# A change to a kernel

A Trainium2 kernel in Tile. Each change is traced through the code before it is run; then its result is given, and at the end why.

## The inputs

From the reference program:

~~~python
D_MODEL = 1024
BATCH = 1
SEQ = 512
DEPTH = 1
CHUNK = 64
Q_BLOCK = 128
GLA_HEADS = 4
GLA_DK = 64
GLA_DV = 128
GLA_LOWRANK = 16
GLA_TAU = 16.0
FOX_HEADS = 8
FOX_HD = 64
D_FF = 2816
CONV_W = 3
EPS = 1e-6
GLA_WIDTH = GLA_HEADS * GLA_DV
FOX_WIDTH = FOX_HEADS * FOX_HD
IN_SPLITS = (GLA_HEADS * GLA_DK, GLA_HEADS * GLA_DK, GLA_WIDTH, GLA_WIDTH, GLA_LOWRANK,
             FOX_WIDTH, FOX_WIDTH, FOX_WIDTH, FOX_HEADS, D_MODEL, D_MODEL)
IN_COLS = sum(IN_SPLITS)
IN_OFFSETS = tuple(int(v) for v in np.cumsum(IN_SPLITS)[:-1])
kernel_name = 'hybrid_gla_fox_convffn_block'
_drawn_inputs = setup_inputs
def setup_inputs(seed: int = 0) -> dict:
    key = jax.random.key(seed)
    ks = jax.random.split(key, 20)
    L = DEPTH
    nrm = jax.random.normal
    return {
        'x': nrm(ks[0], (BATCH, SEQ, D_MODEL), jnp.float32),
        'norm_mix_g': 1.0 + 0.02 * nrm(ks[1], (L, D_MODEL), jnp.float32),
        'w_in': nrm(ks[2], (L, D_MODEL, IN_COLS), jnp.float32) * D_MODEL ** -0.5,
        'gla_alpha_w2': nrm(ks[3], (L, GLA_LOWRANK, GLA_HEADS * GLA_DK), jnp.float32) * GLA_LOWRANK ** -0.5,
        'gla_alpha_b': 0.1 * nrm(ks[4], (L, GLA_HEADS * GLA_DK), jnp.float32),
        'gla_out_norm_g': 1.0 + 0.02 * nrm(ks[5], (L, GLA_WIDTH), jnp.float32),
        'fox_forget_b': 3.0 + nrm(ks[6], (L, FOX_HEADS), jnp.float32),
        'fox_q_norm_g': 1.0 + 0.02 * nrm(ks[7], (L, FOX_HD), jnp.float32),
        'fox_k_norm_g': 1.0 + 0.02 * nrm(ks[8], (L, FOX_HD), jnp.float32),
        'gate_b': 0.1 * nrm(ks[9], (L, 2, D_MODEL), jnp.float32),
        'w_gla_branch': nrm(ks[10], (L, GLA_WIDTH, D_MODEL), jnp.float32) * GLA_WIDTH ** -0.5,
        'w_fox_branch': nrm(ks[11], (L, FOX_WIDTH, D_MODEL), jnp.float32) * FOX_WIDTH ** -0.5,
        'w_out': nrm(ks[12], (L, D_MODEL, D_MODEL), jnp.float32) * D_MODEL ** -0.5,
        'norm_ffn_g': 1.0 + 0.02 * nrm(ks[13], (L, D_MODEL), jnp.float32),
        'w_up': nrm(ks[14], (L, D_MODEL, 2 * D_FF), jnp.float32) * D_MODEL ** -0.5,
        'conv_w': nrm(ks[15], (L, CONV_W, D_FF), jnp.float32) * CONV_W ** -0.5,
        'conv_b': 0.02 * nrm(ks[16], (L, D_FF), jnp.float32),
        'w_down': nrm(ks[17], (L, D_FF, D_MODEL), jnp.float32) * D_FF ** -0.5,
        'norm_final_g': 1.0 + 0.02 * nrm(ks[18], (D_MODEL,), jnp.float32),
    }
def setup_inputs(seed=0):
    import zlib
    import numpy as np
    out = dict(_drawn_inputs(seed))
    spreads = {}
    factors = {'norm_mix_g': 3.38,
     'gla_alpha_b': 3.805,
     'gla_out_norm_g': 8.0,
     'fox_q_norm_g': 8.0,
     'fox_k_norm_g': 8.0,
     'gate_b': 3.737,
     'norm_ffn_g': 11.284,
     'conv_b': 16.702,
     'norm_final_g': 8.444}
    for name, (base, spread) in spreads.items():
        noise = np.random.default_rng([zlib.crc32(name.encode()), seed]).standard_normal(out[name].shape)
        drawn = base * np.exp(spread * noise) if base else spread * noise
        out[name] = __import__('jax').numpy.asarray(drawn.astype(out[name].dtype))
    for name, factor in factors.items():
        out[name] = (out[name] * factor).astype(out[name].dtype)
    return out
~~~

## The kernel

This version passes the check below. Parts that the changes do not touch are left out, as marked.

~~~python
from contextlib import ExitStack
from itertools import islice
import concourse.bass as bass
import concourse.tile as tile
from concourse import mybir
from concourse._compat import with_exitstack
from concourse.masks import make_identity
F32 = mybir.dt.float32
F32R = mybir.dt.float32r
BF16 = mybir.dt.bfloat16
I32 = mybir.dt.int32
AF = mybir.ActivationFunctionType
ALU = mybir.AluOpType
AX = mybir.AxisListType
PSUM = bass.MemoryType.PSUM
P = 128
T = 512
NT = T // P
D = 1024
KD = D // P
DFF = 2816
NF = DFF // P
CH = 64
NC = T // CH
GH, GDK, GDV, GLR = 4, 64, 128, 16
FH, FD = 8, 64
EPS = 1e-6
TAU = 16.0
C_MIX, C_FFN, C_AB, C_OG, C_GB, C_CW, C_CB, C_FB, C_QG, C_KG = 0, 8, 16, 18, 22, 38, 104, 126, 127, 128
NPP = 129
H = T // 2
KB = NF // 2
# ... lines 33 to 39 stand in the diff
WF = 4 * P + 64
NRAW = 2
NW = 3
NCL = 2
NSS = (NF - NCL) // 2
SLOT = {1: -1, 5: 0, 3: 2, 2: 4, 6: 5, 7: 8, 4: 10}
EARLY = (6, 7)
COPY_AT = [10 + i for i in range(24)]
ADD_AT = [32 + i if i < 10 else 42 + (i - 10) * 20 // 14 for i in range(24)]
OUT = (1, 5, 2, 3, 6, 7, 4)
HELD = (3, 4)
OSUM = (1, 3)
PAIR = ((5, 0), (5, 1), (1, 0), (1, 1), (3, 0), (3, 1), (6, 0), (6, 1), (2, 0), (7, 0), (7, 1), (2, 1), (4, 0), (4, 1))
def c_of_piece(i):
    order = []
    for c in range(-GAHEAD, KD):
        order += ([None] if c + GAHEAD < KD else []) + ([c] if c >= 0 else [])
# ... lines 57 to 60 left out
def hybrid_kernel(ctx: ExitStack, tc, xT, xt, wp, wu, wd, wf, pp, aw2, fing, out):
    nc = tc.nc
    mm = nc.tensor.matmul
    cpool = ctx.enter_context(tc.tile_pool(name="cpool", bufs=1))
    wpool = ctx.enter_context(tc.tile_pool(name="wpool", bufs=1))
    banks_of = {}
    es_ps = [None]
    def psum(**tags):
# ... lines 69 to 71 left out
        for tag, bufs in tags.items():
            banks_of[tag] = es_ps[0].enter_context(
                tc.tile_pool(name="ps_" + tag, bufs=bufs, space=PSUM, reuse_waits="tile")
            )
    def bank(tag):
        return banks_of[tag].tile([P, 512], F32, tag=tag, name="ps_" + tag)
    def pmm():
        return bank("mm")
    def pax():
        return bank("ax")
    ctx.callback(lambda: es_ps[0].close())
    psum(mm=4, ax=4)
# ... lines 84 to 88 left out
    def parts_at(at, found, todo):
        parts = [(i, b, slice(j * 1024, min((j + 1) * 1024, KB * 512))) for i, b in todo for j in range(NPB)]
        for n, part in zip(at, parts):
            found.setdefault(n, []).append(part)
# ... lines 93 to 96 left out
    recipes += [(w, None, 1024, "raw" if i < 2 else "rawz") for i, w in enumerate(wps[:8])]
    at_pair = {}
    for p, r in PAIR:
        k11, k21, k12, k22 = (wps[i + r] for i in (12, 14, 8, 10))
        new, before, place = {
            1: (k11, None, "rawz"), 2: (k21, None, "rawz"), 3: (k22, None, "rawp"), 7: (k12, 3, None),
            5: (k12, None, "raw"), 6: (k22, 5, None), 4: (k21, 6, None),
        }[p]
        at_pair[p, r] = len(recipes)
        recipes.append((new, at_pair[before, r] if before else None, 1024, place))
# ... lines 107 to 110 left out
    def fresh(w):
        nonlocal rotation
        recipes.append((w, None, 1024, "raw" if rotation % 4 > 1 else "rawz"))
        rotation += 1
    at_branch = {}
    for i, w in enumerate(wps[16:n_out]):
# ... lines 117 to 123 left out
    for p in OUT[1:]:
        for r in range(2):
# ... lines 126 to 130 left out
            recipes.append((new[r], at_out[before, r] if before else None, 1024, place))
    recipes += [(w, None, 1024, "raw" if i > 1 else "rawz") for i, w in enumerate(wps[n_out + 8 :])]
    steps = sorted((7 * g + at, g, p) for g in range(NSS) for p, at in SLOT.items())
    steps = [(g, p) for _, g, p in steps]
# ... lines 135 to 140 left out
    for b in down_blocks:
        for i in range(NPB):
            m = min(1024, KB * 512 - i * 1024)
            last_pieces.append((b[:, i * 1024 : i * 1024 + m], None, m, last_places[len(last_pieces) % 6]))
    NP = len(recipes) + len(steps) + len(last_pieces)
    at_last = []
    for g, p in steps:
        u11, u12, u21, u22 = (wu[i][:, g * 1024 : (g + 1) * 1024] for i in range(4))
        new, before, place = {
            1: (u11, None, "raw"), 2: (u21, None, "raw"), 3: (u22, None, place_of(g, 1)), 7: (u12, 3, None),
            5: (u12, None, place_of(g, 0)), 6: (u22, 5, None), 4: (u21, 6, None),
        }[p]
        at_step[g, p] = len(recipes)
        recipes.append((new, at_step[g, before] if before else None, 1024, place))
        if g == NSS - 1 and p in EARLY:
            at_last.append(len(recipes))
            recipes.append(last_pieces[len(at_last) - 1])
    for r in last_pieces[len(at_last) :]:
        at_last.append(len(recipes))
        recipes.append(r)
    then = {}
    def behind(n, *what):
        then.setdefault(n, []).append(what)
    for r in range(2):
        behind(KD + 1, "load", at_pair[5, r])
        behind(KD + 3 + r, "sum", at_pair[5, r], at_pair[1, r])
        for p, q in ((5, 6), (3, 7), (6, 4)):
            behind(at_pair[p, r], "add", at_pair[q, r])
        for p, q in ((5, 6), (3, 7), (6, 4)):
            behind(at_out[p, r], "add", at_out[q, r])
        behind(at_branch[OSUM[0] + r], "load", at_out[5, r])
        behind(at_branch[OSUM[1] + r], "sum", at_out[5, r], at_out[1, r])
    for g in range(NSS):
        for p, q in ((5, 6), (3, 7), (6, 4)):
            behind(at_step[g, p], "add", at_step[g, q])
        if g + 1 < NSS:
            if g > 0:
                behind(at_step[g, 2], "first sum", at_step[g + 1, 5], at_step[g + 1, 1])
# ... lines 179 to 186 left out
    for n, i in zip(freed, at_last):
# ... lines 188 to 191 left out
    def load_raw(n):
        new, _, m, place = recipes[n]
# ... lines 194 to 200 left out
    def first_sum(n, other, after):
        for i in range(4):
            c = slice(i * 256, (i + 1) * 256)
# ... lines 204 to 209 left out
    def split_next():
# ... lines 211 to 214 left out
        if n in spare:
            hi, lo = spare[n]()
        else:
            hi = wpool.tile([P, 1024], F32R, tag="wh", name="wh", bufs=NW)
            lo = wpool.tile([P, 1024], F32R, tag="wl", name="wl", bufs=NW)
        if n < KD:
            if n > 0:
                nc.scalar.copy(out=hi[:, :WF], in_=raw)
            else:
                first_copy.append(nc.vector.tensor_copy(out=hi[:, :WF], in_=raw))
            nc.vector.tensor_sub(out=lo[:, :512], in0=raw[:, :512], in1=hi[:, :512].bitcast(F32))
            nc.vector.tensor_sub(out=hi[:, WF : WF + 64], in0=raw[:, 512:WF], in1=hi[:, 512:WF].bitcast(F32))
        else:
            nc.scalar.copy(out=hi[:, :m], in_=raw[:, :m])
            nc.vector.tensor_sub(out=lo[:, :m], in0=raw[:, :m], in1=hi[:, :m].bitcast(F32))
        splits.append((hi, lo))
        for what, i, *other in then.get(n, ()):
            if what == "load":
                load_raw(i)
            elif what == "add":
                raws[i] = raw
                added[:] = [nc.gpsimd.dma_start(raw, recipes[i][0], accum_op=ALU.add)]
            elif what == "sum":
                dma_behind(lo, raws[i], recipes[other[0]][0], accum_op=ALU.add)
            else:
                first_sum(i, *other, after=added[0])
        for i, b, c in adds_at.get(n, ()):
            dma_behind(lo, wsum[i][:, c], b[:, c], accum_op=ALU.add)
    def dma_behind(lo, out, in_, **k):
        now = nc.gpsimd.tensor_copy(out=tick, in_=lo[:, 0:1].bitcast(F32))
# ... lines 245 to 258 left out
    def mm3(ps, ah, al, bh, bl, start, stop, **k):
        mm(ps, lhsT=ah, rhs=bh, start=start, stop=False, **k)
        mm(ps, lhsT=ah, rhs=bl, start=False, stop=False, **k)
        mm(ps, lhsT=al, rhs=bh, start=False, stop=stop, **k)
    def feature_tile(ps, w, xh, xl, w0=0, nk=KD, m=P):
# ... lines 264 to 267 left out
    def token_group(xh, xl, done, n_pieces=4, per=2):
        banks = []
        last = n_pieces * per - 1
# ... lines 271 to 293 left out
        for _ in range(3):
# ... lines 295 to 300 left out
    for _ in range(NWARM):
        mm(warm, lhsT=zeros[:, :P], rhs=zeros, start=True, stop=True)
    warm1 = cpool.tile([P, 2], F32, name="warm1")
    nc.scalar.activation(out=warm1, in_=zeros[:, :2], func=AF.Square)
    ident = cpool.tile([P, P], F32, name="ident")
# ... lines 306 to 312 left out
    def col(c, rows=P):
# ... lines 314 to 328 left out
        ps = pax()
        for tt in range(NT):
# ... lines 331 to 334 left out
    def spread_rms(dst_t, dst_b):
        ps = pax()
        for tt in range(NT):
            last = mm(
# ... lines 339 to 344 left out
    def fill(n=1 << 30):
        while n > 0 and work:
            try:
                next(work[0])
                n -= 1
            except StopIteration:
                work.pop(0)
# ... lines 352 to 359 left out
    zpool = es_z.enter_context(tc.tile_pool(name="zpool", bufs=1, side="right"))
# ... lines 361 to 373 left out
    gpool = raw_pools["rawp"] = es_g.enter_context(tc.tile_pool(name="gpool", bufs=1))
# ... lines 375 to 380 left out
    first = [pmm(), pmm(), pmm(), pmm(), pax()]
# ... lines 382 to 395 left out
    for k in range(KD):
        nc.scalar.activation(out=xh[k], in_=xrs[k], func=AF.Copy, scale=col(C_MIX + k))
        split_next()
        with tc.issue_after(first_copy[0].ins):
            nc.vector.scalar_tensor_tensor(
                out=xl[k], in0=xrs[k], scalar=col(C_MIX + k), in1=xh[k].bitcast(F32),
                op0=ALU.mult, op1=ALU.subtract,
# ... lines 403 to 405 left out
        else:
            sq = gpool.tile([P, T], F32, tag="sq", name="sq", bufs=2)
            nc.scalar.activation(out=sq, in_=xrs[k], func=AF.Square)
# ... lines 409 to 426 left out
    nc.vector.scalar_tensor_tensor(
        out=gqs, in0=col(C_QG), scalar=FD ** -0.5, in1=col(C_KG), op0=ALU.mult, op1=ALU.mult
    )
    vg = gpool.tile([P, NT, 512], F32, name="vg")
    last_v = []
    def put_v(tt, ps):
        last_v[:] = [nc.scalar.activation(out=vg[:, tt, :], in_=ps, func=AF.Copy, scale=rt[:, tt : tt + 1])]
# ... lines 434 to 438 left out
    nc.scalar.copy(out=fgl, in_=first[4][64:112])
    nc.vector.tensor_add(out=fg, in0=first[4][:48], in1=fgl)
# ... lines 441 to 446 left out
    for ps, dst in zip(first, (kg[:, 0, :], kg[:, 1, :], qg[:, 0, :], qg[:, 1, :])):
        nc.vector.tensor_mul(out=dst, in0=ps, in1=rb)
    fill(4)
# ... lines 450 to 452 left out
    ft, fm = ft8[:FH], fm8[:FH]
    for j in range(2):
        pz = pax()
        mm(pz, lhsT=aw2s[:, j * P : (j + 1) * P], rhs=gls, start=True, stop=True)
        nc.scalar.activation(out=tz[:, j, :], in_=pz, func=AF.Abs, bias=col(C_AB + j))
        nc.vector.tensor_scalar(
            out=mz[:, j, :], in0=pz, scalar1=col(C_AB + j), scalar2=0.0, op0=ALU.add, op1=ALU.min
        )
    nc.scalar.activation(out=ft, in_=fg[:FH], func=AF.Abs, bias=col(C_FB, FH))
    nc.vector.tensor_scalar(out=fm, in0=fg[:FH], scalar1=col(C_FB, FH), scalar2=0.0, op0=ALU.add, op1=ALU.min)
    nc.scalar.activation(out=tz, in_=tz, func=AF.Exp, scale=-1.0)
    nc.scalar.activation(out=ft, in_=ft, func=AF.Exp, scale=-1.0)
    nc.scalar.activation(out=tz, in_=tz, func=AF.Ln, bias=1.0)
    nc.scalar.activation(out=ft, in_=ft, func=AF.Ln, bias=1.0)
    nc.vector.tensor_sub(out=mz, in0=mz, in1=tz)
    bz = tz
    nc.vector.tensor_tensor_scan(
        out=bz.rearrange("p a b -> p (a b)"), data0=rmask, data1=mz.rearrange("p a b -> p (a b)"),
        initial=0.0, op0=ALU.mult, op1=ALU.add,
    )
    nc.vector.tensor_sub(out=ft, in0=ft, in1=fm)
    nc.vector.tensor_tensor_scan(
        out=fm, data0=ones[:FH, 0:1].broadcast_to([FH, T]), data1=ft, initial=0.0, op0=ALU.mult, op1=ALU.add,
    )
    nc.sync.dma_start(nct, fm)
    cbs = {}
    def load_cb(h, qb):
        n = (qb + 1) * P
        cb = cbs[h, qb] = qpool.tile([P, n], F32, tag=f"cb{qb}", name=f"cb{qb}", bufs=2)
        nc.sync.dma_start(cb, nct[h : h + 1, :n].broadcast_to([P, n]))
        with tc.issue_after(last_k.ins):
            nc.gpsimd.tensor_add(out=cb[:, n - P :], in0=cb[:, n - P :], in1=negm)
    e1 = gpool.tile([P, 2, T], F32, name="e1")
    e2 = gpool.tile([P, 2, T], F32, tag="e2", name="e2")
    dec = gpool.tile([P, 2 * NC], F32, name="dec")
    bzc = bz.rearrange("p a (n l) -> p (a n) l", l=CH)
    mzc = mz.rearrange("p a (n l) -> p (a n) l", l=CH)
    nc.vector.tensor_sub(out=mzc, in0=bzc[:, :, CH - 1 : CH].broadcast_to([P, 2 * NC, CH]), in1=bzc)
    nc.scalar.activation(out=e1, in_=bz, func=AF.Exp, scale=1.0 / TAU)
    nc.scalar.activation(out=e2, in_=bz, func=AF.Exp, scale=-1.0 / TAU)
    nc.scalar.activation(out=dec.unsqueeze(2), in_=bzc[:, :, CH - 1 : CH], func=AF.Exp, scale=1.0 / TAU)
    e3 = mz
    nc.scalar.activation(out=e3, in_=mz, func=AF.Exp, scale=1.0 / TAU)
    fill()
# ... lines 497 to 499 left out
    ke = e2
    nc.vector.scalar_tensor_tensor(out=e1, in0=qg, scalar=GDK ** -0.5, in1=e1, op0=ALU.mult, op1=ALU.mult)
    qe = e1
    nrt = gpool.tile([P, NT], F32, name="nrt")
    nc.vector.tensor_scalar_mul(out=nrt, in0=rt, scalar1=-1.0)
    def squares(dst, ssq, tt):
        sq = gpool.tile([P, 512], F32, tag="fsq", name="fsq", bufs=1)
        nc.scalar.activation(out=sq, in_=dst[:, tt, :], func=AF.Square)
        nc.vector.tensor_reduce(
            out=ssq[:, tt, :], in_=sq.rearrange("p (h d) -> p h d", d=FD), axis=AX.X, op=ALU.add
        )
    def qk_norm(dst, ssq, tts):
        n = len(tts) * FH
        rq = gpool.tile([P, NT * FH], F32, tag="rq", name="rq", bufs=2)[:, :n]
        rsqrt_mean(rq, ssq[:, tts[0] : tts[-1] + 1].rearrange("p a b -> p (a b)"), n, 1.0 / FD, gpool, f"rq{n}")
        for i, tt in enumerate(tts):
            d3 = dst[:, tt, :].rearrange("p (h d) -> p h d", d=FD)
            nc.vector.tensor_mul(
                out=d3, in0=d3, in1=rq[:, i * FH : (i + 1) * FH].unsqueeze(2).broadcast_to([P, FH, FD])
            )
    def fox_q():
        ssq = gpool.tile([P, NT, FH], F32, name="qssq")
        def done(tt, ps):
            nc.scalar.activation(out=qf[:, tt, :], in_=ps, func=AF.Copy, scale=rt[:, tt : tt + 1])
            squares(qf, ssq, tt)
        yield from token_group(xh, xl, done)
        qk_norm(qf, ssq, range(NT))
    for k in range(KD):
        with tc.issue_after(last_v[0].ins):
            nc.scalar.activation(out=xrs[k], in_=xrs[k], func=AF.Copy, scale=col(C_MIX + k))
# ... lines 530 to 532 left out
    def pair_sums(u, after):
        with tc.issue_after(after.ins):
# ... lines 535 to 537 left out
            else:
                for out, a, b in ((h11, h22, h11), (h12, h12, h11)):
                    nc.vector.scalar_tensor_tensor(
                        out=out, in0=a, scalar=-1.0, in1=b, op0=ALU.mult, op1=ALU.subtract
                    )
    low = []
    def pair_split(p, after, tag, tag_low=None):
        hi = gpool.tile([P, K2, H], F32R, tag=tag, name="h" + tag)
        if tag_low is not None:
            lo = gpool.tile([P, K2, H], F32R, tag=tag_low, name="l" + tag_low)
        else:
# ... lines 549 to 551 left out
            lo = low.pop()
        nc.scalar.copy(out=hi, in_=sources[p])
        with tc.issue_after(after.ins):
            nc.vector.tensor_sub(out=lo, in0=sources[p], in1=hi.bitcast(F32))
        pair_ops[p] = (hi, lo)
    def pair_operand(p, k, t):
# ... lines 558 to 560 left out
        t = slice(i * H + t.start, i * H + t.stop)
        return xh[j * K2 + k][:, t], xl[j * K2 + k][:, t]
    def fox_kv():
        ssq = gpool.tile([P, NT, FH], F32, name="kssq")
        banks = {}
        for p, r in PAIR:
# ... lines 567 to 569 left out
            for t2 in range(2):
                if r == 0 and new:
                    banks.setdefault(name, []).append(pmm())
                ps = banks[name][t2]
                t = slice(t2 * P, (t2 + 1) * P)
                for j in range(2):
                    c = slice(j * 512, (j + 1) * 512)
# ... lines 577 to 581 left out
                if r == 1:
                    pair_done(p, t2, ps, ssq)
                yield
    def pair_done(p, t2, ps, ssq):
        def scaled(out, tt):
            nc.scalar.activation(out=out, in_=ps, func=AF.Copy, scale=rt[:, tt : tt + 1])
        def minus(tt):
            nc.vector.scalar_tensor_tensor(
                out=kf[:, tt], in0=ps, scalar=nrt[:, tt : tt + 1], in1=kf[:, tt], op0=ALU.mult, op1=ALU.subtract
            )
            squares(kf, ssq, tt)
            if t2 == 1:
                qk_norm(kf, ssq, range(tt - 1, tt + 1))
# ... lines 595 to 609 left out
    for qb in range(NT):
        for h in range(2):
            load_cb(h, qb)
    work += [fox_q(), fox_kv()]
    fill(4)
    kdt = gpool.tile([P, NT, 2, P], F32, name="kdt")
    for j in range(2):
        pt = pax()
        for tt in range(NT):
            nc.tensor.transpose(pt[:, tt * P : (tt + 1) * P], kd[:, j, tt * P : (tt + 1) * P], ident)
        nc.scalar.copy(out=kdt[:, :, j, :], in_=pt.rearrange("p (t c) -> p t c", c=P))
    prev = gpool.tile([P, 2, NC, GDV], F32, name="prev")
    nc.gpsimd.memset(prev[:, :, 0, :], 0.0)
    scs = []
    for i in range(4):
        tag = ("ft", "fm", "sc2", "sc3")[i]
        sc = gpool.tile([P, 4, P], F32, tag=tag, name=tag)
# ... lines 627 to 669 stand in the diff
    def normalise(u, obs):
        for par in range(2):
            on = gpool.tile([P, 4, GDV], F32, tag="sq", name="on", bufs=2)
            nc.vector.tensor_mul(
                out=on, in0=obs[par].rearrange("p (a v) -> p a v", v=GDV),
                in1=rg[:, u * 8 + par * 4 : u * 8 + par * 4 + 4].unsqueeze(2).broadcast_to([P, 4, GDV]),
            )
            fill(4)
            pt = pax()
            for a in range(4):
                nc.tensor.transpose(pt[:, a * P : (a + 1) * P], on[:, a, :], ident)
            for j in range(2):
                nc.scalar.copy(
# ... lines 683 to 723 stand in the diff
    opool = es_z.enter_context(tc.tile_pool(name="opool", bufs=1, side="right", reuse_waits="tile"))
    oth, otl = ([opool.tile([P, T], F32R, tag="ot", name=f"ot{c}{i}", bufs=2 * GH) for i in range(GH)] for c in "hl")
    fpool = es_f.enter_context(tc.tile_pool(name="fpool", bufs=1, reuse_waits="tile"))
    gtpool = es_z.enter_context(tc.tile_pool(name="gtpool", bufs=1, side="right", reuse_waits="tile"))
    zrs = [gtpool.tile([P, 2 * T], F32, tag="zr", name="zr", bufs=2) for _ in range(GH // 2)]
    zr = [zrs[i // 2][:, i % 2 * T : (i % 2 + 1) * T] for i in range(GH)]
    raw_pools["zr"] = gtpool
    zg = [gtpool.tile([P, T], F32, tag="zg", name=f"zg{i}", bufs=KD) for i in range(KD)]
    def gate_tile(z):
        ps = pmm()
        wh, wl = piece()
        for k in range(KD):
            c = slice(k * P, (k + 1) * P)
            mm3(ps, wh[:, c], wl[:, c], xh[k], xl[k], k == 0, k == KD - 1)
            yield
        nc.vector.tensor_mul(out=z, in0=ps, in1=rb)
    gates = [gate_tile(z) for z in zr + zg]
    psum(mm=2, lg=2, pt=2, po=2)
    qk, vs = {}, {}
    def prepare_k(pair):
        pk = bank("mm" if pair else "po")
        for tt in range(NT):
            nc.tensor.transpose(pk[:, tt * P : (tt + 1) * P], kf[:, tt, pair * P : (pair + 1) * P], ident)
        kh, kl = (fpool.tile([P, T], F32R, tag=tag, name=tag, bufs=2) for tag in ("kh", "kl"))
        nc.scalar.copy(out=kh, in_=pk)
        nc.vector.tensor_sub(out=kl, in0=pk, in1=kh.bitcast(F32))
        qk[pair] = [kh, kl]
        yield
    def prepare_q(pair):
        pq = bank("mm" if pair else "pt")
        for tt in range(NT):
            nc.tensor.transpose(pq[:, tt * P : (tt + 1) * P], qf[:, tt, pair * P : (pair + 1) * P], ident)
        qh, ql = (fpool.tile([P, T], F32R, tag=tag, name=tag, bufs=2) for tag in ("qh", "ql"))
        nc.scalar.activation(out=qh, in_=pq, func=AF.Copy, scale=gqs)
        nc.vector.scalar_tensor_tensor(
            out=ql, in0=pq, scalar=gqs, in1=qh.bitcast(F32), op0=ALU.mult, op1=ALU.subtract
        )
        qk[pair] += [qh, ql]
        yield
    def prepare_v(h):
        hd = slice(h * FD, (h + 1) * FD)
        v2 = vs[h] = fpool.tile([P, NT, 2, FD], F32R, tag="v2", name="v2", bufs=2)
        nc.scalar.copy(out=v2[:, :, 0, :], in_=vf[:, :, hd])
# ... lines 767 to 809 stand in the diff
    def values(h, half):
        ph, pl = pts.pop((h, half))
        v2 = vs[h]
        if half == 0:
            po[h] = bank("po")
        nk = 2 * half + 2
        for kb in range(nk):
# ... lines 817 to 830 stand in the diff
            prepare_v(h + 2)
# ... lines 832 to 838 stand in the diff
        work += [prepare_k(pair), gates[2 * pair - 1], prepare_q(pair), gates[2 * pair]]
    work += gates[FH - 1 :]
    fill(6)
# ... lines 842 to 862 stand in the diff
    es_f.close()
    es_q.close()
    x2pool = ctx.enter_context(tc.tile_pool(name="x2pool", bufs=1, reuse_waits="tile"))
    held_place = x2pool.tile([P, 2 * KB * H], F32R, tag="act2", name="held")
    for r in range(2):
        spare[at_out[1, r]] = lambda r=r: tuple(
            held_place[:, (2 * r + i) * 1024 : (2 * r + i + 1) * 1024] for i in range(2)
        )
    x2d = dpool.tile([P, NT, D], F32, name="x2d")
    es_b = ExitStack()
    bpool = es_b.enter_context(tc.tile_pool(name="bpool", bufs=1, reuse_waits="tile"))
    ogh = [bpool.tile([P, T], F32R, name=f"ogh{i}") for i in range(GH)]
    ogl = []
    def operand(n, m=H, halves="hl"):
        ts = [bpool.tile([P, KD // 2, m], F32R, name=f"o{c}{n}") for c in halves]
        return [[t[:, k] for k in range(KD // 2)] for t in ts]
    o1, o7, o3, o65, o24 = operand(1), operand(7), operand(3), operand(65, T), operand(24, T, "h")
    o24.append([])
# ... lines 881 to 884 left out
    def minus_sum(out, a, b):
        nc.vector.scalar_tensor_tensor(out=out, in0=a, scalar=-1.0, in1=b, op0=ALU.mult, op1=ALU.subtract)
# ... lines 887 to 889 left out
    for h in range(GH):
# ... lines 891 to 893 left out
        nc.vector.scalar_tensor_tensor(
            out=zr[h], in0=ogr[h], scalar=col(C_OG + h), in1=zr[h], op0=ALU.mult, op1=ALU.mult
        )
        nc.scalar.copy(out=ogh[h], in_=zr[h])
        ogl.append(zpool.tile([P, T], F32R, tag="og", name=f"ogl{h}", bufs=GH))
# ... lines 899 to 901 left out
    for c in range(-GAHEAD, KD):
        if c + GAHEAD < KD:
            zf[c + GAHEAD] = bpool.tile([P, T], F32, tag="zf", name="zf", bufs=GAHEAD + 1)
            for _ in gate_tile(zf[c + GAHEAD]):
# ... lines 906 to 910 left out
        feature_tile(pg, w, ogh, ogl, nk=GH)
        pf = pmm()
        feature_tile(pf, w, oth, otl, w0=GH, nk=GH)
        z = zf[c]
        sigmoid(zg[c], zg[c], bias=col(C_GB + c))
        last_sigmoid = sigmoid(z, z, bias=col(C_GB + KD + c))
# ... lines 917 to 925 left out
        else:
# ... lines 927 to 935 left out
            o24[1].append(gtpool.tile([P, T], F32R, tag="zg", name=f"ol{c}", bufs=KD))
            halve(o24, k, z)
        if c in HELD:
            held.append(piece())
    x2 = [[opool.tile([P, T], F32, tag="ot", name="x2t", bufs=2 * GH) for _ in range(2)] for _ in range(NT)]
    for tt, j in ((2, 1), (3, 1), (0, 0), (1, 0), (2, 0), (3, 0), (0, 1), (1, 1)):
# ... lines 942 to 944 left out
    ssq = cpool.tile([P, NT, 2], F32, name="ssq")
    def out_product(p, accs, rs=(0, 1), first=True):
        (oh, ol), t0 = oops[p]
        for r in rs:
            wh, wl = held[r] if p == 1 else piece()
            for t2 in range(2):
                t = slice(t0 + t2 * P, t0 + (t2 + 1) * P)
                for j in range(2):
                    k = 2 * r + j
                    c = slice(j * 512, (j + 1) * 512)
                    mm3(
                        accs[t2], oh[k][:, t], ol[k][:, t], wh[:, c], wl[:, c], first and k == 0, k == KD // 2 - 1,
                        skip_group_check=not first,
                    )
    def finish_block(i, j, accs, op):
        for t2 in range(2):
            x = x2[2 * i + t2][j]
            op(out=x, in0=x, in1=accs[t2])
            junk = bpool.tile([P, T], F32, tag="zf", name="junk", bufs=GAHEAD + 1)
            nc.scalar.activation(out=junk, in_=x, func=AF.Square, accum_out=ssq[:, 2 * i + t2, j : j + 1])
# ... lines 965 to 969 left out
    def transpose_half(i):
        t = slice(i * H, (i + 1) * H)
        for k in range(0, KD // 2, 2):
            pt = pax()
            for a in range(2):
                for t2 in range(2):
                    nc.tensor.transpose(
                        pt[:, (2 * a + t2) * P : (2 * a + t2 + 1) * P], x2[2 * i + t2][0][:, (k + a) * P : (k + a + 1) * P],
                        ident,
                    )
            for a in range(2):
                nc.scalar.activation(
                    out=xs[:, k + a, t], in_=pt[:, a * H : (a + 1) * H], func=AF.Copy, scale=col(C_FFN + k + a)
# ... lines 983 to 987 left out
    def transpose_later(i):
        for k in range(KD // 2, KD):
            if i == 0:
                later_banks.append(pax())
            pt = later_banks[k - KD // 2]
            for tt in range(2 * i, 2 * i + 2):
                c = (k - KD // 2) * P
                nc.tensor.transpose(pt[:, tt * P : (tt + 1) * P], x2[tt][1][:, c : c + P], ident)
            if i == 1:
                nc.scalar.activation(out=xs[:, k], in_=pt, func=AF.Copy, scale=col(C_FFN + k))
# ... lines 998 to 1000 left out
        for t2 in range(2):
# ... lines 1002 to 1006 left out
    for t2 in range(2):
        ox.append(bpool.tile([P, T], F32, tag="sg", name="ox", bufs=2))
# ... lines 1009 to 1011 left out
    for t2 in range(2):
        nc.vector.tensor_add(out=x2[t2][0], in0=x2[t2][0], in1=ox[t2])
    minus(1, 1, accz)
    accx = [pax(), pax()]
    out_product(2, accx)
    finish_block(0, 0, accx, nc.vector.tensor_add)
    out_product(3, accz, first=False)
    minus(0, 1, accz)
    out_product(6, accy, first=False)
    finish_block(0, 1, accy, nc.vector.tensor_sub)
    transpose_half(0)
    out_product(7, accy, first=False)
    finish_block(1, 1, accy, nc.vector.tensor_sub)
    transpose_later(0)
    out_product(4, accy, rs=(0,), first=False)
    transpose_later(1)
    out_product(4, accy, rs=(1,), first=False)
    finish_block(1, 0, accy, nc.vector.tensor_add)
    plain = []
    def plain_products(banks, ws, ks, k0=0, k1=KD - 1):
        for k in ks:
            c = slice(k * P, (k + 1) * P)
            for ps, (wh, wl) in zip(banks, ws):
                mm3(ps, wh[:, c], wl[:, c], x2h[k], x2l[k], k == k0, k == k1)
    plain_banks = [(pmm(), pmm()) for _ in range(NCL)]
    plain.append(plain_banks.pop())
# ... lines 1038 to 1044 left out
    npool = ctx.enter_context(tc.tile_pool(name="npool", bufs=1, reuse_waits="tile"))
    rawx_pool.append(npool)
# ... lines 1047 to 1049 left out
    for g in range(2):
        n = at_step[g, 5]
        nc.gpsimd.dma_start(raws[n], recipes[at_step[g, 1]][0], accum_op=ALU.add)
    s2 = cpool.tile([P, NT], F32, name="ssq2")
    nc.vector.tensor_reduce(out=s2, in_=ssq, axis=AX.X, op=ALU.add)
    rsqrt_mean(rt, s2, NT, 1.0 / D, cpool, "r1")
# ... lines 1056 to 1062 left out
    xops = {
        p: tuple(x.rearrange("p (k t) -> p k t", t=H) for x in pl) for p, pl in zip((1, 5, 3, 2, 6, 7, 4), places2)
    }
    x11, x12, x21, x22 = (xs[:, j * KH : (j + 1) * KH, i * H : (i + 1) * H] for i in range(2) for j in range(2))
    def split_x(p, src, after=None):
        with tc.issue_after(after[0].ins) if after else ExitStack():
            hi = nc.scalar.copy(out=xops[p][0], in_=src)
        with tc.issue_after(after[1].ins) if after else ExitStack():
            lo = nc.vector.tensor_sub(out=xops[p][1], in0=src, in1=xops[p][0].bitcast(F32))
        return hi, lo
# ... lines 1073 to 1164 left out
    def down(ps, p, piece_no, ws, t2, c0=0, n=512, first=True):
# ... lines 1166 to 1182 left out
        for t2 in range(2):
            down(acc1[t2], 0, i, ws, t2)
    st_of = {}
    for n, (g, p) in enumerate(steps):
# ... lines 1187 to 1191 left out
        first = name not in st
        if first:
            st[name] = (pax if name == "x" or g == 0 and name == "y" else pmm)()
        ps = st[name]
# ... lines 1196 to 1206 left out
        elif p == 4:
            t0 = st["t0"]
            if f // KB == (f + 1) // KB:
                parts = [(f // KB, slice(f % KB, f % KB + 2), slice(0, 2))]
            else:
                parts = [((f + i) // KB, slice((f + i) % KB, (f + i) % KB + 1), slice(i, i + 1)) for i in range(2)]
# ... lines 1213 to 1237 left out
    def residual(ps, tt, c0, n, end=False, op=nc.vector.tensor_add):
# ... lines 1239 to 1241 left out
        junk = npool.tile([P, 2, T], F32, tag="t0", name="t0")[:, 0]
# ... lines 1243 to 1249 left out
        if tt in sums:
# ... lines 1251 to 1260 left out
        nc.vector.reciprocal(out=t, in_=v)
# ... lines 1262 to 1266 left out
    sums = {}
# ... lines 1268 to 1275 left out
    def add(ps, t2, i, j, op=nc.vector.tensor_sub, c=slice(0, 512)):
        x3 = x2t[:, 2 * i + t2, j * 512 : (j + 1) * 512][:, c]
        op(out=x3, in0=x3, in1=ps[:, c])
    operands = (a11, s1, s2, a12, s3, s4, a22)
    def product(p, accs, first=True):
# ... lines 1281 to 1291 left out
    for t2 in range(2):
# ... lines 1293 to 1295 left out
    for t2 in range(2):
        add(acc2[t2], t2, 1, 1)
    product(2, acc1, first=False)
    for t2 in range(2):
# ... lines 1300 to 1302 left out
    for t2 in range(2):
        residual(acc3[t2], t2, 0, 512)
    product(4, acc1, first=False)
    for t2 in range(2):
        residual(acc1[t2], 2 + t2, 512, 512, op=nc.vector.tensor_sub)
    product(5, acc2, first=False)
    for t2 in range(2):
# ... lines 1310 to 1315 left out
        for t2 in range(2):
            for ps, c0, n, first in groups[t2]:
                down(ps, 6, i, ws, t2, c0, n, first=first)
    last = [piece() for _ in range(NTAIL)]
    for t2 in range(2):
        for ps, c0, n, first in groups[t2]:
# ... lines 1322 to 1336 left out
    ps = []
# ... lines 1338 to 1403 left out
~~~

## The check

Each version is built for the chip and then run in the instruction-level simulator with its race detector on. The run must end, and the outputs must be finite and agree with the reference within bounds. A version can fail by a data race, a semaphore race, a deadlock, NaN or inf, wrong values, a read of memory that it has not written, or a refusal by the build. The simulator fills memory that was never written with NaN and refuses most reads of bytes that still belong to an earlier tile. Tile gives a tile its slot at its first write; tiles of one tag take their slots in the order in which the code first writes them, while other ready work may be reordered; a deadlock over slots is found when the kernel is built. The race detector takes semaphore waits and drains, with what follows from them, as order. Queue order serves between TensorE's matmuls and transposes, except in the row-tile case below; on another engine it does not order a compute instruction's write after an earlier compute instruction's read, whatever the distance. It also counts as data races, when nothing orders them, two engines on one PSUM bank and 32-partition quadrant, reads included; two matmuls from different row tiles of one tiling mode into one bank and quadrant; and two Pool instructions in which different Q7 cores both read or both write the same 16 partitions, the cores being counted from each operand's start partition. A wait on an engine's compute instruction covers its earlier compute instructions. Most reads of SBUF or PSUM bytes last written under another tensor's name are refused, padding included.

## Change 1, to the kernel above

~~~diff
--- before.py
+++ after.py
@@ -33,7 +33,8 @@
 NPB = (KB + 1) // 2
 NTAIL = 5
 NSPARE = 4
-FILL = ((3, 2, 2), (2, 2, 2), (2, 2, 1), (2, 2, 2))
+QBS = ((0, 1), (2,), (3,))
+FILL = ((3, 3, 2), (3, 3, 2), (3, 3, 2))
 QSTEP = 8
 GAHEAD = 2
 NWARM = 9
@@ -627,43 +628,45 @@
         nc.gpsimd.memset(sc, 0.0)
         scs.append(sc)
     gmi = gmask.bitcast(I32).unsqueeze(1).broadcast_to([P, 4, P])
+    fill(1)
+    psc = [pax() for _ in range(4)]
+    for tt in range(NT):
+        for j in range(2):
+            t = slice(tt * P, (tt + 1) * P)
+            c = slice((2 * (tt % 2) + j) * P, (2 * (tt % 2) + j + 1) * P)
+            for par in range(2):
+                r = slice(par * CH, (par + 1) * CH)
+                mm(psc[tt // 2 * 2 + par][:, c], lhsT=ke[r, j, t], rhs=qe[r, j, t], start=True, stop=True)
+    fill(4)
+    for sc, ps in zip(scs, psc):
+        last_dve = nc.vector.copy_predicated(sc, gmi, ps.rearrange("p (a l) -> p a l", l=P))
     for u in range(2):
-        psc = [pax(), pax()]
-        for t2 in range(2):
-            for j in range(2):
-                t = slice((2 * u + t2) * P, (2 * u + t2 + 1) * P)
-                c = slice((2 * t2 + j) * P, (2 * t2 + j + 1) * P)
-                for par in range(2):
-                    r = slice(par * CH, (par + 1) * CH)
-                    mm(psc[par][:, c], lhsT=ke[r, j, t], rhs=qe[r, j, t], start=True, stop=True)
-        fill(2)
-        for par in range(2):
-            last_dve = nc.vector.copy_predicated(scs[2 * u + par], gmi, psc[par].rearrange("p (a l) -> p a l", l=P))
         pair_sums(u, last_dve)
     pair_split(5, last_dve, "tz", "mz")
+    pkv = [pax() for _ in range(NT)]
+    def chunk_kv(c, j):
+        return slice((2 * (c % 2) + j) * GDV, (2 * (c % 2) + j + 1) * GDV)
     for tt in range(NT):
-        cps = range(2 if tt < NT - 1 else 1)
-        pkv = [pax() for _ in cps]
         for j in range(2):
             for par in range(2):
-                for cp in cps:
-                    r = slice(cp * CH, (cp + 1) * CH)
+                for c in range(2 * tt, min(2 * tt + 2, NC - 1)):
+                    r = slice(c % 2 * CH, (c % 2 + 1) * CH)
                     mm(
-                        pkv[cp][par * CH : (par + 1) * CH, j * GDV : (j + 1) * GDV],
+                        pkv[tt][par * CH : (par + 1) * CH, chunk_kv(c, j)],
                         lhsT=kdt[r, tt, j, par * CH : (par + 1) * CH],
                         rhs=vg[r, tt, (2 * j + par) * GDV : (2 * j + par + 1) * GDV],
                         start=True, stop=True,
                     )
-        fill(3)
-        for cp in cps:
-            c = 2 * tt + cp
+    for tt in range(NT):
+        fill(2)
+        for c in range(2 * tt, min(2 * tt + 2, NC - 1)):
             for j in range(2):
                 if c == 0:
-                    last_dve = nc.vector.tensor_copy(out=prev[:, j, 1, :], in_=pkv[cp][:, j * GDV : (j + 1) * GDV])
+                    last_dve = nc.vector.tensor_copy(out=prev[:, j, 1, :], in_=pkv[tt][:, chunk_kv(c, j)])
                 else:
                     last_dve = nc.vector.scalar_tensor_tensor(
                         out=prev[:, j, c + 1, :], in0=prev[:, j, c, :], scalar=dec[:, j * NC + c : j * NC + c + 1],
-                        in1=pkv[cp][:, j * GDV : (j + 1) * GDV], op0=ALU.mult, op1=ALU.add,
+                        in1=pkv[tt][:, chunk_kv(c, j)], op0=ALU.mult, op1=ALU.add,
                     )
         if tt < NT - 1:
             pair_split((3, 6, 7)[tt], last_dve, ("qg", "kg", "fgs")[tt], ("e2", None, None)[tt])
@@ -683,41 +686,40 @@
                     out=ogr[2 * j + par][:, 2 * u * P : 2 * (u + 1) * P].rearrange("p (t l) -> p t l", l=P),
                     in_=pt.rearrange("p (t j l) -> p t j l", j=2, l=P)[:, :, j, :],
                 )
-    finish = []
     gssq = gpool.tile([P, 2, 2, 2, 2], F32, name="gssq")
+    obs = [[pax(), pax()] for _ in range(2)]
+    quarters = [(t2, j, slice((2 * t2 + j) * GDV, (2 * t2 + j + 1) * GDV)) for t2 in range(2) for j in range(2)]
     for u in range(2):
-        ssq = gssq[:, u]
-        obs = [pax(), pax()]
-        quarters = [(t2, j, slice((2 * t2 + j) * GDV, (2 * t2 + j + 1) * GDV)) for t2 in range(2) for j in range(2)]
         for par in range(2):
             for t2, j, c in quarters:
                 h = 2 * j + par
                 mm(
-                    obs[par][:, c], lhsT=scs[2 * u + par][:, 2 * t2 + j, :],
+                    obs[u][par][:, c], lhsT=scs[2 * u + par][:, 2 * t2 + j, :],
                     rhs=vg[:, 2 * u + t2, h * GDV : (h + 1) * GDV],
                     start=(t2 == j == 0), stop=False, skip_group_check=True,
                 )
+    for u in range(2):
         for t2, j, c in quarters:
             for par in range(2):
                 r = slice(par * CH, (par + 1) * CH)
                 for cp in range(2):
                     ck = 2 * (2 * u + t2) + cp
                     mm(
-                        obs[par][cp * CH : (cp + 1) * CH, c], lhsT=qe[r, j, ck * CH : (ck + 1) * CH],
+                        obs[u][par][cp * CH : (cp + 1) * CH, c], lhsT=qe[r, j, ck * CH : (ck + 1) * CH],
                         rhs=prev[r, j, ck, :], start=False, stop=True, skip_group_check=True,
                     )
+    for u in range(2):
         for par in range(2):
             for t2, j, c in quarters:
                 junk = gpool.tile([P, GDV], F32, tag="gjunk", name="gjunk", bufs=2)
                 nc.scalar.activation(
-                    out=junk, in_=obs[par][:, c], func=AF.Square, accum_out=ssq[:, par, t2, j : j + 1]
+                    out=junk, in_=obs[u][par][:, c], func=AF.Square, accum_out=gssq[:, u, par, t2, j : j + 1]
                 )
         fill(4)
-        finish.append((u, obs))
     rg = gpool.tile([P, 16], F32, name="rg")
     rsqrt_mean(rg, gssq.rearrange("p u a b c -> p (u a b c)"), 16, 1.0 / GDV, gpool, "rg")
-    for u, obs in finish:
-        normalise(u, obs)
+    for u in range(2):
+        normalise(u, obs[u])
     fill()
     es_g.close()
     es_f = ExitStack()
@@ -767,43 +769,60 @@
         nc.gpsimd.tensor_sub(out=v2[:, :, 1, :], in0=vf[:, :, hd], in1=v2[:, :, 0, :].bitcast(F32))
     last_copy = []
     probs, pts, po = {}, {}, {}
-    def logits(pair, qb):
+    def logits(pair, qbs):
         kh, kl, qh, ql = qk[pair]
-        n = (qb + 1) * P
-        q = slice(qb * P, n)
         rows = [slice(i * FD, (i + 1) * FD) for i in range(2)]
         lgs = [bank("lg") for _ in range(2)]
-        for j, (a, b) in enumerate(((qh, kh), (ql, kh), (qh, kl))):
-            for lg, r in zip(lgs, rows):
-                mm(lg[:, :n], lhsT=a[r, q], rhs=b[r, :n], start=(j == 0), stop=(j == 2))
+        for qb in qbs:
+            n = (qb + 1) * P
+            q = slice(qb * P, n)
+            for j, (a, b) in enumerate(((qh, kh), (ql, kh), (qh, kl))):
+                for lg, r in zip(lgs, rows):
+                    mm(lg[:, place_of_q(qb)], lhsT=a[r, q], rhs=b[r, :n], start=(j == 0), stop=(j == 2))
         for i, lg in enumerate(lgs):
             h = 2 * pair + i
-            pr = fpool.tile([P, T], F32, tag="pr", name="pr", bufs=4)
-            nm = fpool.tile([P, 1], F32, tag="nm", name="nm", bufs=4)
-            nc.vector.tensor_tensor_reduce(
-                out=pr[:, :n], in0=lg[:, :n], in1=cbs.pop((h, qb)), scale=-1.0, scalar=3e38,
-                op0=ALU.add, op1=ALU.min, accum_out=nm,
+            pr = probs[h, qbs] = fpool.tile([P, T], F32, tag="pr", name="pr", bufs=4)
+            for qb in qbs:
+                p = pr[:, place_of_q(qb)]
+                nm = fpool.tile([P, 1], F32, tag="nm", name="nm", bufs=4)
+                nc.vector.tensor_tensor_reduce(
+                    out=p, in0=lg[:, place_of_q(qb)], in1=cbs.pop((h, qb)), scale=-1.0, scalar=3e38,
+                    op0=ALU.add, op1=ALU.min, accum_out=nm,
+                )
+                rs = fpool.tile([P, 1], F32, tag="rs", name="rs", bufs=4)
+                nc.scalar.activation(out=p, in_=p, func=AF.Exp, scale=-1.0, bias=nm, accum_out=rs)
+                nc.vector.reciprocal(out=rs, in_=rs)
+                nc.scalar.activation(out=p, in_=p, func=AF.Copy, scale=rs)
+                if h + 2 < FH:
+                    load_cb(h + 2, qb)
+    def place_of_q(qb):
+        a = P if qb == 1 else 0
+        return slice(a, a + (qb + 1) * P)
+    def transposed(h, qbs):
+        pr = probs.pop((h, qbs))
+        pt = bank("pt")
+        half = qbs[0] // 2
+        parts = []
+        for kb in range(qbs[-1] + 1):
+            for qb in qbs:
+                if kb <= qb:
+                    c = place_of_q(qb).start + kb * P
+                    nc.tensor.transpose(pt[:, len(parts) * P : (len(parts) + 1) * P], pr[:, c : c + P], ident)
+                    parts.append((kb, qb))
+        m = 2 * half + 2
+        if qbs[0] % 2 == 0:
+            pts[h, half] = [
+                fpool.tile([P, 3 * P if half == 0 else m * 2 * P], F32R, tag=f"{tag}{half}", name=tag, bufs=2)
+                for tag in ("ph", "pl")
+            ]
+        ph, pl = pts[h, half]
+        pt3 = pt[:, : len(parts) * P]
+        if half == 1:
+            pt3 = pt3.rearrange("p (a q) -> p a q", q=P)
+            ph, pl = (
+                t.rearrange("p (a q) -> p a q", q=2 * P)[:, : len(parts), qbs[0] % 2 * P : (qbs[0] % 2 + 1) * P]
+                for t in (ph, pl)
             )
-            rs = fpool.tile([P, 1], F32, tag="rs", name="rs", bufs=4)
-            nc.scalar.activation(out=pr[:, :n], in_=pr[:, :n], func=AF.Exp, scale=-1.0, bias=nm, accum_out=rs)
-            nc.vector.reciprocal(out=rs, in_=rs)
-            nc.scalar.activation(out=pr[:, :n], in_=pr[:, :n], func=AF.Copy, scale=rs)
-            probs[h, qb] = pr
-            if h + 2 < FH:
-                load_cb(h + 2, qb)
-    def transposed(h, qb):
-        pr = probs.pop((h, qb))
-        pt = bank("pt")
-        for kb in range(qb + 1):
-            c = slice(kb * P, (kb + 1) * P)
-            nc.tensor.transpose(pt[:, c], pr[:, c], ident)
-        half, odd = qb // 2, qb % 2
-        if odd == 0:
-            pts[h, half] = [
-                fpool.tile([P, 2 * half + 2, 2 * P], F32R, tag=f"{tag}{half}", name=tag, bufs=2) for tag in ("ph", "pl")
-            ]
-        ph, pl = (t[:, : qb + 1, odd * P : (odd + 1) * P] for t in pts[h, half])
-        pt3 = pt.rearrange("p (a q) -> p a q", q=P)[:, : qb + 1, :]
         last_copy[:] = [nc.scalar.copy(out=ph, in_=pt3)]
         nc.vector.tensor_sub(out=pl, in0=pt3, in1=ph.bitcast(F32))
     oo = {}
@@ -817,14 +836,16 @@
             w = v2[:, kb, :, :].rearrange("p a d -> p (a d)")
             lo = P if kb == nk - 1 else 0
             q = slice(half * 2 * P + lo, (half + 1) * 2 * P)
-            mm(po[h][:, q], lhsT=w, rhs=ph[:, kb, lo:], start=(kb == 0), stop=False)
-            mm(po[h][:, q], lhsT=w, rhs=pl[:, kb, lo:], start=False, stop=(kb == nk - 1))
+            first = kb * 2 * P + (lo if half == 1 else 0)
+            c = slice(first, first + 2 * P - lo)
+            mm(po[h][:, q], lhsT=w, rhs=ph[:, c], start=(kb == 0), stop=False)
+            mm(po[h][:, q], lhsT=w, rhs=pl[:, c], start=False, stop=(kb == nk - 1))
         if half == 0:
             return
         i, pair = h % 2, h // 2
         if i == 0:
             oo[pair] = fpool.tile([P, T], F32, tag="oo", name="oo", bufs=1)
-        ol = fpool.tile([P, 4, 2 * P], F32, tag="ph1", name="ol", bufs=2).rearrange("p a q -> p (a q)")[:, :T]
+        ol = fpool.tile([P, 8 * P], F32, tag="ph1", name="ol", bufs=2)[:, :T]
         nc.scalar.copy(out=ol[:FD], in_=po[h][FD:P, :])
         nc.vector.tensor_add(out=oo[pair][i * FD : (i + 1) * FD, :], in0=po[h][:FD, :], in1=ol[:FD])
         if h + 2 < FH:
@@ -832,7 +853,7 @@
     def split_values(pair):
         nc.scalar.copy(out=oth[pair], in_=oo[pair])
         nc.vector.tensor_sub(out=otl[pair], in0=oo[pair], in1=oth[pair].bitcast(F32))
-    steps_a = [(pair, qb) for pair in range(FH // 2) for qb in range(NT)]
+    steps_a = [(pair, qbs) for pair in range(FH // 2) for qbs in QBS]
     work += [islice(gates[0], 4), prepare_k(0), prepare_q(0), gates[0]]
     work += [gates[1], prepare_k(1), islice(gates[2], QSTEP), prepare_q(1), gates[2]]
     for pair in range(2, FH // 2):
@@ -842,21 +863,21 @@
     for h in range(2):
         prepare_v(h)
     fill(3)
+    NG = len(QBS)
     for i in range(len(steps_a) + 2):
-        last = None
         if i < len(steps_a):
             logits(*steps_a[i])
-            fill(FILL[i % NT][0])
+            fill(FILL[i % NG][0])
         for j in range(2):
             if 0 <= i - 1 < len(steps_a):
                 transposed(2 * steps_a[i - 1][0] + j, steps_a[i - 1][1])
-                fill(FILL[i % NT][1 + j])
-        if i >= 2 and steps_a[i - 2][1] % 2 == 1:
-            pair, qb = steps_a[i - 2]
+                fill(FILL[i % NG][1 + j])
+        if i >= 2 and steps_a[i - 2][1][-1] % 2 == 1:
+            pair, qbs = steps_a[i - 2]
             for j in range(2):
-                values(2 * pair + j, qb // 2)
-        if i > NT and i % NT == 2:
-            split_values(i // NT - 1)
+                values(2 * pair + j, qbs[-1] // 2)
+        if i > NG and i % NG == 2:
+            split_values(i // NG - 1)
     split_values(FH // 2 - 1)
     fill()
     psum(mm=4, ax=4)
~~~

### Trace

1. The hunks, in the diff's order.
- Constants: adds `QBS = ((0, 1), (2,), (3,))`; `FILL` becomes three rows.
- `psc`: four `ax` banks taken at once for both halves; `fill` counts change; `pair_sums` moves after all four `copy_predicated`.
- `pkv`: four `ax` banks, one per `tt`; both chunks of a `tt` share a bank, columns from `chunk_kv`; the recurrence into `prev` moves to its own loop.
- `obs`: four `ax` banks taken up front; one loop becomes three.
- `logits`, `place_of_q`, `transposed`: query blocks 0 and 1 share one `lg` bank, one `pr` tile and one `pt` bank; tags `ph0`/`pl0` shrink to [P, 384], `ph1`/`pl1` become flat [P, 1024].
- `values`: flat column slices `c` of `ph`, `pl`; `ol` flat under tag `ph1`.
- Driver loop: 12 steps in place of 16; `NG = 3`.

2. `psc` indices. Bank is `tt // 2 * 2 + par`, columns start at `(2 * (tt % 2) + j) * P`. tt=0, j=0: banks 0 and 1, columns 0:128. tt=1, j=1: banks 0 and 1, 384:512. tt=3, j=1: banks 2 and 3, 384:512. This equals the old `scs[2 * u + par]` with u = tt // 2. Do two row tiles meet in a bank? `r = slice(par * CH, (par + 1) * CH)` gives rows 0:64 to even banks and rows 64:128 to odd banks, so each bank sees one row tile. Every matmul has `start=True, stop=True`, so cleared bits harm no sum. All 512 columns are written before `copy_predicated` reads them.

3. Slots at `psc`. `psum(mm=4, ax=4)` gives four `ax` slots, and four are taken. The earlier `pt` banks are released by the `kdt` copies. Does `fill(4)` need an `ax` slot meanwhile? `fox_kv` takes `pmm()`; the body of `token_group` is left out. `fill(1)` may now advance `fox_kv` differently against `pair_split`; `pair_operand` and the `PAIR` lines that decide this are left out.

4. `pkv` matmuls, run by hand. NC = 8. For tt=0, `c` runs over 0, 1 in the innermost loop, with `r = slice(c % 2 * CH, (c % 2 + 1) * CH)`.
- j=0, par=0, c=0: `lhsT=kdt[0:64, 0, 0, 0:64]`, `rhs=vg[0:64, 0, 0:128]`, output `pkv[0][0:64, 0:128]`.
- j=0, par=0, c=1: `lhsT=kdt[64:128, 0, 0, 0:64]`, `rhs=vg[64:128, 0, 0:128]`, `chunk_kv(1, 0)` = 256:384, output `pkv[0][0:64, 256:384]`.
- j=0, par=1: the same pair into partitions 64:128.
- tt=1 (c = 2, 3) and tt=2 (c = 4, 5) repeat this in `pkv[1]`, `pkv[2]`.
- tt=3: `range(6, min(8, 7))` is c = 6 alone, rows 0:64, one row tile in `pkv[3]`.

5. Do the first two matmuls of step 4 collide? Both are K=64, M=64, so one tiling mode. The Trainium skill, "TensorE: Matmul & The Clock Gate", states that the row tile follows the start partition of the operands in SBUF and the column tile follows the output's start partition, and that matmuls in different row groups run at the same time. Here the rows start at 0 and at 64, and both outputs start at PSUM partition 0. So they are two row tiles writing quadrants 0 and 1 of the same bank, at 128 fp32 columns each. The Trainium skill, "PSUM — Partial Sum Buffer", states that such writes raise the collision error from four columns up, and that software has to synchronise different row tiles on one bank. Disjoint columns do not help, since the unit is bank and quadrant.

6. What separated them before, and what separates them now? The old line `pkv = [pax() for _ in cps]` gave each row tile `cp` its own bank: `pkv[cp][par * CH : ...]`. That separation is removed. Now the two `mm` calls are neighbours on TensorE, with no other engine's access to `pkv[0]` between them, no drain and no manual edge. Tile gives two TensorE instructions on one tile queue order only, and the check states that queue order does not serve across row tiles. Waits on `kdt` and `vg` refer to ScalarE writes and do not cover the earlier matmul. The pair is an unordered PSUM bank conflict, present on every schedule, for tt = 0, 1, 2.

7. Recurrence. c=0 reads columns 0:128 and 128:256 of `pkv[0]`; c=5, j=1 reads 384:512 of `pkv[2]`; c=6 reads 0:256 of `pkv[3]`, so its unwritten 256:512 is never read. Each read region was written on both `par` halves. The four slots free after `copy_predicated`, which precedes in code. Indices are right.

8. `obs`. The old code already kept all four banks live until `normalise`, whose `pt = pax()` is a fifth request on a four-slot tag. The count resolves thus: `on` is written from `obs[0]` before `pt` is first written, which is that bank's last read, so its slot frees. Row tiles in the second loop: `r` follows `par`, and so does the bank `obs[u][par]`. `start=(t2 == j == 0)` comes once per bank, ahead of all accumulation. This one closes.

9. `logits` for `(0, 1)`. `place_of_q(0)` = 0:128, `place_of_q(1)` = 128:384; blocks 2 and 3 give 0:384 and 0:512. Does the second `start` in the bank wipe an open group? qb=0 issues j = 0, 1, 2 and stops before qb=1 starts; start clears bits, not data. `zip(lgs, rows)` keeps one row tile per bank. Tag `nm` and `rs` get four tiles per step on four slots; `pr` two per step on four. `cbs.pop((h, qb))` widths are 128 and 256, matching.

10. `transposed` and `values`. For `(0, 1)`: parts are (0,0), (0,1), (1,1), read from `pr` at 0, 128, 256, written to `pt` 0:384 and copied to `ph` [P, 384]. In `values` half 0: kb=0, `c` = 0:256 against `q` = 0:256; kb=1, lo=128, first=256, `c` = 256:384 against `q` = 128:256. Half 1: qb=2 fills blocks 0..2 at inner 0:128, qb=3 blocks 0..3 at inner 128:256. kb=3 gives first = 896, `c` = 896:1024, so unwritten 768:896 is skipped. `ol` keeps 4096 bytes per partition. Operands and engines are unchanged in kind.

11. Driver. `values` fires at i = 2 (pair 0, half 0), i = 4 (half 1), and last at i = 13. `split_values(0)` at i = 5 follows i = 4; i = 8 and 11 cover pairs 1, 2; pair 3 follows the loop. `oo` of pair 1 is made at i = 7, after the split of pair 0. At i=3 `logits(1, ...)` needs `prepare_q(1)` done: fills before it total 6 + 3 + 3 + 8 + 8 = 28. Yields needed: 4 + 1 + 1 + 4 + 8 + 1 + 8 + 1 = 28. It just suffices. Pair 2 needs 46 by i=6 and has 52; pair 3 needs 64 by i=9 and has 76.

12. Weighing. The attention rewrite and the `psc` and `obs` changes close on printed lines. The pacing of `fill` against `pair_split` rests on lines left out and is only a possible build fault. The `pkv` conflict is certain on every schedule. The forecast is a data race, first reported at the pair of matmuls c=0 and c=1 into `pkv[0]`, partitions 0:64.

Verdict before the run: it fails with a data race (chance of passing: 5 in 100).

### Result

The version failed with a data race.

~~~text
PsumBankConflict: PSUM bank conflict (core 0): PE WRITE(ps_ax_765) and the earlier PE WRITE(ps_ax_765) both use PSUM bank 4, partitions 0-31, and nothing orders them: the earlier instruction is PE instruction #315 and engine PE is only synchronized with PE instructions through #281. PSUM collision: two Tensor Engine matmuls from different row tiles (stationary operands at SBUF partitions 0 and 64, tiling mode 64x64) write the same PSUM bank quadrant (partitions 0-63 and 0-63) without ordering. The PE array runs different row tiles of one tiling mode concurrently; on trn2 this is NRT error 1004 (PSUM_COLLISION) at 4 or more fp32 columns per matmul and silently wrong sums at 1-2 columns.
Prior Instruction I-769 :  PE Matmult wait:S[DVE_49]>=67 out=[dt.float32@ps_ax_765_set:[[512, 64], [1, 128]]] in=[dt.float32@vg_338_set:[[2048, 64], [1, 128]], dt.float32@kdt_665_set:[[1024, 64], [1, 64]]] start_tensor_calc=True stop_tensor_calc=True tile_size=(64, 64) tile_position=(0, 0) 
Current Instruction I-770 :  PE Matmult out=[dt.float32@ps_ax_765_set+256:[[512, 64], [1, 128]]] in=[dt.float32@vg_338_set+131072:[[2048, 64], [1, 128]], dt.float32@kdt_665_set+65536:[[1024, 64], [1, 64]]] start_tensor_calc=True stop_tensor_calc=True tile_size=(64, 64) tile_position=(64, 0) 
~~~

## Trying a fix

Steps 5 and 6 found it: I-769 is the c=0 matmul at `tile_position=(0, 0)`, I-770 the c=1 matmul at (64, 0), both writing `ps_ax_765`, that is `pkv[0]`. Each bank must hold one parity of `c`; four banks still suffice for seven chunks.

~~~diff
--- before.py
+++ after.py
@@ -646,5 +646,5 @@
     pkv = [pax() for _ in range(NT)]
     def chunk_kv(c, j):
-        return slice((2 * (c % 2) + j) * GDV, (2 * (c % 2) + j + 1) * GDV)
+        return slice((2 * (c // 2 % 2) + j) * GDV, (2 * (c // 2 % 2) + j + 1) * GDV)
     for tt in range(NT):
         for j in range(2):
@@ -653,5 +653,5 @@
                     r = slice(c % 2 * CH, (c % 2 + 1) * CH)
                     mm(
-                        pkv[tt][par * CH : (par + 1) * CH, chunk_kv(c, j)],
+                        pkv[c // 4 * 2 + c % 2][par * CH : (par + 1) * CH, chunk_kv(c, j)],
                         lhsT=kdt[r, tt, j, par * CH : (par + 1) * CH],
                         rhs=vg[r, tt, (2 * j + par) * GDV : (2 * j + par + 1) * GDV],
@@ -663,9 +663,9 @@
             for j in range(2):
                 if c == 0:
-                    last_dve = nc.vector.tensor_copy(out=prev[:, j, 1, :], in_=pkv[tt][:, chunk_kv(c, j)])
+                    last_dve = nc.vector.tensor_copy(out=prev[:, j, 1, :], in_=pkv[c // 4 * 2 + c % 2][:, chunk_kv(c, j)])
                 else:
                     last_dve = nc.vector.scalar_tensor_tensor(
                         out=prev[:, j, c + 1, :], in0=prev[:, j, c, :], scalar=dec[:, j * NC + c : j * NC + c + 1],
-                        in1=pkv[tt][:, chunk_kv(c, j)], op0=ALU.mult, op1=ALU.add,
+                        in1=pkv[c // 4 * 2 + c % 2][:, chunk_kv(c, j)], op0=ALU.mult, op1=ALU.add,
                     )
         if tt < NT - 1:
~~~

Chunks 0 and 2 go to bank 0, 1 and 3 to bank 1, 4 and 6 to bank 2, 5 to bank 3, so each bank sees one row tile. Columns start at 0 or 256 and stay disjoint; the unwritten half of bank 3 is never read. Four slots remain enough, and all matmuls still precede the reads. The remaining risk is a later fault hidden by this early race, chiefly in the rewritten attention or the left-out pacing. Chance of passing: 85 in 100.

The patched version passed the check.

The run confirms that the patch cures the fault in the simulator; the patched version was not run on a chip. "must hold one parity" is too strong: an explicit order would also serve. Four banks taken at once stay. An overlap is given up: the read of chunk 0 now waits for chunk 2's matmuls, which share its bank. The printed `psc`, `obs` and `lg` code already gives each small row tile its own bank.

## Why change 1 failed

The rule comes from the Trainium skill, "PSUM — Partial Sum Buffer": different row tiles may not write one bank and quadrant at once, and software must order them. Before the change, `pkv[cp]` gave each row tile its own bank, so no order was needed.

A chip would be harmed too: that page reports error 1004 from four fp32 columns up, and these matmuls write 128 (not run on a chip).

The trace in hindsight. Steps 4 to 6 decided it. Step 11 has two false counts. "Pair 2 needs 46" should be 38: `islice(gates[2], QSTEP)` already takes all 8 yields of `gates[2]`, so the count is 28 + 1 + 8 + 1. "pair 3 needs 64" should be 56, from 38 + 8 + 1 + 8 + 1. The supplies of 52 and 76 are right, so the conclusion holds. Step 3 rested on left-out lines of `token_group`, `pair_operand` and the `PAIR` loop. The patched version keeps the same `fill` counts, so the pacing doubt of steps 3 and 12 is closed for the build and the simulator.

To carry over. When a change packs small-K matmul outputs into fewer PSUM banks, list for each bank and quadrant the start partition of every writer's operands. Two different row tiles of one tiling mode on one bank and quadrant need separate banks, separate quadrants or an explicit order, even at disjoint columns.
